# A change to a kernel

A Trainium2 kernel in Tile. Each change is traced through the code before it is run; then its result is given, and at the end why.

## The inputs

From the reference program:

~~~python
D_MODEL = 1024
BATCH = 1
SEQ = 256
DEPTH = 2
MIX_W = D_MODEL // 4
N_BRANCH = 4
CHUNK = 64
EPS = 1e-6
ROPE_BASE = 10000.0
CONV_K = 4
RET_HEADS = 4
RET_DK = MIX_W // RET_HEADS
RET_DV = MIX_W // RET_HEADS
SSD_HEADS = 4
SSD_P = MIX_W // SSD_HEADS
SSD_N = 128
SSD_GROUPS = 2
SSD_CONV_CH = MIX_W + 2 * SSD_GROUPS * SSD_N
GLA_HEADS = 4
GLA_DK = MIX_W // (2 * GLA_HEADS)
GLA_DV = MIX_W // GLA_HEADS
GLA_RANK = 16
GLA_TAU = 16.0
ML_HEADS = 4
ML_DK = MIX_W // ML_HEADS
ML_DV = MIX_W // ML_HEADS
D_FF = 2816
N_EXPERTS = 8
TOP_K = 2
EXPERT_FF = 2816
IN_SIZES = (
    MIX_W, MIX_W, MIX_W, MIX_W,
    MIX_W, SSD_CONV_CH, SSD_HEADS,
    GLA_HEADS * GLA_DK, GLA_HEADS * GLA_DK, MIX_W, MIX_W, GLA_RANK,
    2 * MIX_W, MIX_W, MIX_W, ML_HEADS, ML_HEADS,
    N_BRANCH * D_MODEL,
)
IN_COLS = sum(IN_SIZES)
Q_BLOCK = 128
NEG_INF = -1e30
MLA_HEADS = 8
QK_NOPE = 64
QK_ROPE = 32
V_HEAD = 64
Q_LORA = 256
KV_LORA = 128
ROPE_THETA = 10000.0
POOL_GROUPS = 4
def setup_inputs(seed=0):
    out = dict(first_inputs(seed))
    for name, value in second_inputs(seed + 1).items():
        if name != "x":
            out[name + "_2"] = value
    return out
def setup_inputs(seed=0):
    import zlib
    import numpy as np
    out = dict(_drawn_inputs(seed))
    spreads = {}
    factors = {'ret_norm_g': 4.864,
     'gla_norm_g': 2.789,
     'ml_conv_b': 3.07,
     'ml_b_i': 64.0,
     'ml_norm_g': 8.0,
     'g_cq_2': 5.71,
     'g_ckv_2': 3.471}
    for name, (base, spread) in spreads.items():
        noise = np.random.default_rng([zlib.crc32(name.encode()), seed]).standard_normal(out[name].shape)
        drawn = base * np.exp(spread * noise) if base else spread * noise
        out[name] = jnp.asarray(drawn.astype(out[name].dtype))
    for name, factor in factors.items():
        out[name] = (out[name] * factor).astype(out[name].dtype)
    return out
~~~

## The kernel

This version passes the check below. Parts that the changes do not touch are left out, as marked.

~~~python
from contextlib import ExitStack, contextmanager
import numpy as np
import concourse.bass as bass
import concourse.tile as tile
from concourse import mybir
F32 = mybir.dt.float32
F32R = mybir.dt.float32r
I32 = mybir.dt.int32
AF = mybir.ActivationFunctionType
ALU = mybir.AluOpType
AX = mybir.AxisListType
PSUM = bass.MemoryType.PSUM
D = 1024
S = 256
KD = D // 128
FF = 2816
NE = 8
EPS = 1e-6
NEG = -1e30
KH = 2
K2 = KH // 2
def const_tables():
# ... lines 23 to 33 left out
    ang = (t.astype(np.float32)[None, :] * np.tile(inv.astype(np.float32), 4)[:, None]).astype(np.float32)
# ... lines 35 to 59 left out
CBASE = ["U", "L", "ones", "before", "iota1"]
CONE = ["caus", "mneg", "qcos", "qsin", "kcos", "ksin", "gsub", "gblk", "hmask", "bmask"]
CTWO = ["mcos", "msin", "rcnt"]
def pack(parts):
    off, cols, n = {}, [], 0
    for name, a in parts:
        a = np.asarray(a)
        if a.shape[0] < 128:
            a = np.concatenate([a, np.zeros((128 - a.shape[0], a.shape[1]), a.dtype)], 0)
        off[name] = (n, a.shape[1])
        n += a.shape[1]
        cols.append(a)
    return np.ascontiguousarray(np.concatenate(cols, 1)), off
def fm(v):
    return np.ascontiguousarray(v.reshape(-1, 128).T)
def bc(v):
    return np.broadcast_to(v.reshape(1, -1), (128, v.size))
GAINS = [("mix_norm_g", 0), ("mix_norm_g", 1), ("ffn_norm_g", 0), ("ffn_norm_g", 1), ("final_norm_g", None),
# ... lines 78 to 100 left out
class Net:
    def __init__(self, ctx, tc, A, offs, stop=None):
        self.tc, self.nc, self.A, self.offs, self.stop = tc, tc.nc, A, offs, stop
        nc = tc.nc
        self.const = ctx.enter_context(tc.tile_pool(name="const", bufs=1))
        self.wp = ctx.enter_context(tc.tile_pool(name="wp", bufs=1))
        self.act = ctx.enter_context(tc.tile_pool(name="act", bufs=1))
        self.ps = ctx.enter_context(tc.tile_pool(name="ps", bufs=4, space=PSUM))
        lead = self.const.tile([128, A["lead"].shape[1]], F32, name="lead")
        self.x = [self.const.tile([128, D], F32, name=f"x{t}") for t in range(2)]
        self.xss = self.new_ss()
        self.cb = self.const.tile([128, A["cbase"].shape[1]], F32, name="cbase")
# ... lines 113 to 125 left out
        self.cone = self.const.tile([128, 1], F32, name="cone1")
        nc.vector.memset(self.cone, 1.0)
    def mm(self, name="mm"):
        return self.ps.tile([128, 512], F32, tag="mm", name=name)
    def sm(self, name="sm"):
        return self.ps.tile([128, 512], F32, tag="sm", name=name)
    def wload(self, src, width=512):
        nc = self.nc
        srcs = src if isinstance(src, list) else [src]
        k = srcs[0].shape[0] // 128
        n = sum(a.shape[1] for a in srcs)
        out = []
        with self.prio(WPRIO):
            raw = self.wp.tile([128, RAWCOLS], F32, tag="raw", name="raw", bufs=RAWBUFS)
            rv = raw[:, :k * n].rearrange("p (k c) -> p k c", k=k)
            c = 0
            for a in srcs:
                nc.sync.dma_start(rv[:, :, c:c + a.shape[1]], a.rearrange("(k p) c -> p k c", p=128))
                c += a.shape[1]
            for kk in range(k):
                row = []
                for c in range(0, n, width):
                    m = min(width, n - c)
                    hi = self.wp.tile([128, 512], F32R, tag="whi", name="whi", bufs=SPBUFS)
                    lo = self.wp.tile([128, 512], F32R, tag="wlo", name="wlo", bufs=SPBUFS)
                    self.split(hi[:, :m], lo[:, :m], rv[:, kk, c:c + m])
                    row.append((hi, lo))
                out.append(row)
        return out
    @contextmanager
    def prio(self, p):
        old = self.tc.cur_priority
        self.tc.cur_priority = p
        yield
        self.tc.cur_priority = old
    def mm3(self, out, a, b, start, stop):
        mm = self.nc.tensor.matmul
        mm(out, a[0], b[0], start=start, stop=False)
        mm(out, a[1], b[0], start=False, stop=False)
        mm(out, a[0], b[1], start=False, stop=stop)
    def split(self, hi, lo, src, scale=None):
        nc = self.nc
        if scale is None:
            nc.scalar.copy(hi, src)
            nc.vector.tensor_tensor(lo, src, hi.bitcast(F32), ALU.subtract)
        else:
            nc.scalar.activation(hi, src, AF.Copy, scale=scale)
            nc.vector.scalar_tensor_tensor(lo, src, scale, hi.bitcast(F32), ALU.mult, ALU.subtract)
    def rstd(self, ss, inv_n, pool, tag, mul=1.0):
        nc = self.nc
        n = ss.shape[-1]
        v, y, u, z = [pool.tile([128, n], F32, tag="rs" + tag + a, name="rs" + a, bufs=2) for a in "vyuz"]
# ... lines 178 to 190 left out
    def gain(self, src):
        g = self.T([128, D], "gain")
        with self.prio(CPRIO):
            self.nc.sync.dma_start(g, src.partition_broadcast(128))
        return g
    def sumsq(self, src, ss, junk):
        self.nc.scalar.activation(junk[:, :src.shape[-1]], src, AF.Square, accum_out=ss)
    def sq_half(self, src, ss, c, scale=1.0):
        junk = self.act.tile([128, 512], F32, tag="junk", name="junk", bufs=2)
        self.nc.scalar.activation(junk, src, AF.Square, scale=scale, accum_out=ss[:, c:c + 1])
    def new_ss(self):
        return [self.act.tile([128, 2], F32, tag=f"xss{t}", name="xss", bufs=2) for t in range(2)]
    def rstd_of(self, ss):
        s = self.act.tile([128, 1], F32, tag="nss", name="nss", bufs=2)
        self.tt(s, ss[:, 0:1], ss[:, 1:2], ALU.add)
        return self.rstd(s, 1.0 / D, self.act, "n")
    def norm_begin(self, g):
        self.ng = g
        self.nhT = [self.act.tile([128, KD, S], F32R, tag=f"hT{i}", name=f"hT{i}") for i in range(2)]
    def norm_tile(self, t):
        nc, hT, g = self.nc, self.nhT, self.ng
        ts = slice(t * 128, (t + 1) * 128)
        for q in range(0, KD, 4):
            p = self.sm("pT")
            for k in range(4):
                nc.tensor.transpose(p[:, k * 128:(k + 1) * 128], self.x[t][:, (q + k) * 128:(q + k + 1) * 128],
                                    self.ident)
            for k in range(4):
                self.split(hT[0][:, q + k, ts], hT[1][:, q + k, ts], p[:, k * 128:(k + 1) * 128],
                           g[:, q + k:q + k + 1])
    def norm_scale(self, rs=None, feat=True):
        nc = self.nc
        rr = self.act.tile([128, 4], F32, tag="rr", name="rr", bufs=2)
        if rs is None:
            s = self.act.tile([128, 2], F32, tag="nss2", name="nss2", bufs=2)
# ... lines 226 to 230 left out
        if feat:
            rb = self.act.tile([128, S], F32, tag="rb", name="rb", bufs=2)
            dg = self.act.tile([128, S], F32, tag="dg", name="dg")
# ... lines 234 to 242 left out
    def keep_t(self, out, p, t):
        self.nc.scalar.activation(out, p, AF.Copy, scale=self.r[t])
    def keep_f(self, out, p):
        n = p.shape[-1] // S
        rb = self.rb[:p.shape[0]]
        if n == 1:
            self.tt(out, p, rb, ALU.mult)
        else:
            self.tt(out.rearrange("p (a s) -> p a s", a=n), p.rearrange("p (a s) -> p a s", a=n),
                    rb.unsqueeze(1).to_broadcast([p.shape[0], n, S]), ALU.mult)
    def to_T(self, hT, h, t, n, scale=None):
        nc = self.nc
        for q in range(0, n, 4):
            m = min(4, n - q)
            p = self.sm("pT")
            for k in range(m):
                nc.tensor.transpose(p[:, k * 128:(k + 1) * 128], h[:, (q + k) * 128:(q + k + 1) * 128], self.ident)
            pv = p[:, :m * 128].rearrange("p (k i) -> p k i", k=m)
            self.split(hT[0][:, q:q + m, t * 128:(t + 1) * 128], hT[1][:, q:q + m, t * 128:(t + 1) * 128], pv,
                       scale)
    def tok(self, hT, k, t):
        return (hT[0][:, k, t * 128:(t + 1) * 128], hT[1][:, k, t * 128:(t + 1) * 128])
    def gemm(self, hT, src, parts, by_tile=False):
        nc = self.nc
        nK = src.shape[0] // 128
        outs = []
        for p in parts:
            if p[0] == "t":
                outs.append([self.mm(), self.mm()])
            else:
                outs.append(None)
        nf = sum(p[0] == "f" for p in parts)
        fb = self.fb = [self.mm() for _ in range((nf + 1) // 2)]
        j = 0
        for i, p in enumerate(parts):
            if p[0] == "f":
                outs[i] = fb[j // 2][:, (j % 2) * S:(j % 2 + 1) * S]
                j += 1
        if by_tile:
            ws = [self.wload(src[k0 * 128:(k0 + KH) * 128, :]) for k0 in range(0, nK, KH)]
            for t in range(2):
                for k in range(nK):
                    hi, lo = ws[k // KH][k % KH][0]
                    for p, o in zip(parts, outs):
                        cs = slice(p[1], p[1] + p[2])
                        self.mm3(o[t][:, :p[2]], self.tok(hT, k, t), (hi[:, cs], lo[:, cs]), k == 0, k == nK - 1)
            return outs
        for k0 in range(0, nK, KH):
            nk = min(KH, nK - k0)
            w = self.wload(src[k0 * 128:(k0 + nk) * 128, :])
            self.gemm_half(hT, w, k0, nk, nK, parts, outs)
        return outs
    def gemm_half(self, hT, w, k0, nk, nK, parts, outs):
        for kk in range(nk):
            k = k0 + kk
            hi, lo = w[kk][0]
            st, sp = k == 0, k == nK - 1
            jf = 0
            for p, o in zip(parts, outs):
                if p[0] == "t":
                    c0, n = p[1], p[2]
                    for t in range(2):
                        self.mm3(o[t][:, :n], self.tok(hT, k, t),
                                 (hi[:, c0:c0 + n], lo[:, c0:c0 + n]), st, sp)
                else:
                    self.mmf(o, p[1](hi), p[1](lo), hT, k, st and jf % 2 == 0, sp)
                    jf += 1
    def T(self, shape, tag, dt=F32, bufs=1):
        return self.mx.tile(shape, dt, tag=tag, name=tag, bufs=bufs)
    def slot(self, shape, name):
        return self.view(self.mx.tile([128, 512], F32, tag="slot", name=name, bufs=NSLOT), shape)
    def eslot(self, shape, name):
        return self.view(self.mx.tile([128, 512], F32, tag="eslot", name=name, bufs=NESLOT), shape)
    @staticmethod
    def view(t, shape):
        n = int(np.prod(shape[1:]))
        v = t[:shape[0], :n]
        if len(shape) == 3:
            return v.rearrange("p (a b) -> p a b", a=shape[1])
        if len(shape) == 4:
            return v.rearrange("p (a b c) -> p a b c", a=shape[1], b=shape[2])
        return v
    def P(self, name):
        o, w = self.offs[self.pp_name][name + str(self.layer)]
        return self.pp[:, o:o + w]
    def half(self, name):
        o, w = self.offs[self.pp_name][name + str(self.layer)]
        o -= self.offs[self.pp_name]["ssd_conv_b" + str(self.layer)][0]
        return self.convh[:, o:o + w]
    def tt(self, out, a, b, op):
        self.nc.vector.tensor_tensor(out, a, b, op)
    def silu2(self, out, src):
        self.nc.scalar.activation(out, src, AF.Tanh, scale=0.5)
        self.nc.vector.scalar_tensor_tensor(out, out, 1.0, src, ALU.add, ALU.mult)
    def log_sig_parts(self, z, tag, scale=1.0):
        nc = self.nc
        shp = list(z.shape)
        m0, e, ln = [self.T(shp, tag + n) for n in "mel"]
        nc.vector.tensor_scalar(m0, z, 0.0, scale, ALU.min, ALU.mult)
        nc.scalar.activation(e, z, AF.Abs)
        nc.scalar.activation(e, e, AF.Exp, scale=-1.0)
        nc.scalar.activation(ln, e, AF.Ln, bias=self.cone[:, 0:1])
        return m0, e, ln
    def conv_silu(self, src, w, b, taps, out):
        nc = self.nc
        acc = self.T([128, S], "cva", bufs=2)
        sg = self.T([128, S], "cvs", bufs=2)
        nc.scalar.activation(acc, src, AF.Identity, bias=b, scale=w[:, taps - 1:taps])
        for s in range(1, taps):
            nc.vector.scalar_tensor_tensor(acc[:, s:], src[:, :S - s], w[:, taps - 1 - s:taps - s],
                                           acc[:, s:], ALU.mult, ALU.add)
        nc.scalar.activation(sg, acc, AF.Tanh)
        nc.vector.scalar_tensor_tensor(out, sg, 1.0, acc, ALU.add, ALU.mult)
    def head_out(self, o, gate, g, tag, add=0.0):
        nc = self.nc
        sq = self.slot([128, 8, 64], "hsq")
        ss = self.T([128, 8], "hss", bufs=2)
        y = self.slot([128, 8, 64], "hy")
        o8 = o.rearrange("p (a d) -> p a d", d=64)
        nc.scalar.activation(sq, o8, AF.Square)
        nc.vector.tensor_reduce(ss, sq, AX.X, ALU.add)
        r = self.rstd(ss, 1.0 / 64, self.mx, "h", 0.5)
        self.tt(y, o8, r.unsqueeze(2).to_broadcast([128, 8, 64]), ALU.mult)
        yf = y.rearrange("p a d -> p (a d)")
        nc.vector.scalar_tensor_tensor(yf, gate, add, yf, ALU.add, ALU.mult)
        return self.br_T(y.rearrange("p (t a) d -> p t (a d)", t=2), g, 2, tag)
    def br_T(self, y, g, n, tag):
        nc = self.nc
        hl = [self.T([128, n, S], f"{tag}{i}", F32R) for i in range(2)]
        for q in range(0, n, 2):
            p = self.sm("pT")
            for k in range(2):
                for t in range(2):
                    nc.tensor.transpose(p[:, k * S + t * 128:k * S + t * 128 + 128],
                                        y[:, t, (q + k) * 128:(q + k + 1) * 128], self.ident)
            if g is None:
                pv = p.rearrange("p (k s) -> p k s", k=2)
                self.split(hl[0][:, q:q + 2, :], hl[1][:, q:q + 2, :], pv)
            else:
                for k in range(2):
                    self.split(hl[0][:, q + k, :], hl[1][:, q + k, :], p[:, k * S:(k + 1) * S],
                               g[:, q + k:q + k + 1])
        return hl
    def retention(self, qk, vg):
        nc, K = self.nc, self.K
# ... lines 388 to 447 left out
    def ssd(self, szp, xb, bcp, dt):
# ... lines 449 to 463 left out
        R = [self.slot([128, 4, 128], "sR") for _ in range(2)]
# ... lines 465 to 487 left out
        for blk in range(3):
# ... lines 489 to 494 left out
            G = self.slot([128, 2, 2, 128], "sG")
# ... lines 496 to 513 left out
        for t in range(2):
            self.sumsq(y[:, t], ss[:, t:t + 1], sm_[t])
        r = self.rstd(ss, 1.0 / 1024, self.mx, "s", 0.5)
        for t in range(2):
            nc.vector.tensor_scalar(y[:, t], y[:, t], r[:, t:t + 1], None, ALU.mult)
        return self.br_T(y, self.P("ssd_norm_g"), 2, "ys")
    def gla(self, qp, kp, vg, gap):
        nc, K, C = self.nc, self.K, self.C
# ... lines 522 to 533 left out
        m0, _, ln = self.log_sig_parts(p[:, :S], "gl", 1.0 / 16)
# ... lines 535 to 545 left out
        kb = self.T([128, 7, 128], "gkb")
# ... lines 547 to 583 left out
        A = []
# ... lines 585 to 612 left out
    def mlstm(self, qkp, vo, lf, ip):
# ... lines 614 to 623 left out
        R = [self.slot([128, 4, 128], "mR") for _ in range(2)]
# ... lines 625 to 633 left out
        m = self.T([128, 2, 4], "mm_")
        mx = self.T([128, 3, 4], "mmx")
        nc.vector.tensor_copy(m.rearrange("p t h -> p (t h)"), pc[:, :8])
        mneg = K["mneg"].unsqueeze(1).to_broadcast([128, 4, 128])
        dms = []
        for blk in range(3):
# ... lines 640 to 645 left out
            else:
                nc.tensor.matmul(p, C["U"], R[blk // 2], start=True, stop=True)
                self.tt(dm, p.rearrange("p (h j) -> p h j", h=4), mneg, ALU.add)
            nc.vector.tensor_reduce(mx[:, blk], dm, AX.X, ALU.max)
            self.tt(m[:, (blk + 1) // 2], m[:, (blk + 1) // 2], mx[:, blk], ALU.max)
            dms.append(dm)
        nm = self.T([128, 2, 4], "mnm")
# ... lines 653 to 658 left out
        for t in range(2):
            nj = 128 * (t + 1)
            for par in range(2):
                p = self.sm()
                r0 = slice(64 * par, 64 * par + 64)
                for hh in range(2):
                    nc.tensor.matmul(p[:, hh * nj:hh * nj + nj], us[0][r0, hh, t * 128:t * 128 + 128], us[1][r0, hh, :nj],
                                     start=True, stop=True)
                pv = p[:, :2 * nj].rearrange("p (h j) -> p h j", h=2)
# ... lines 668 to 678 left out
        nc.scalar.activation(em, nm, AF.Exp)
        nc.vector.scalar_tensor_tensor(den, den, -1.0, den, ALU.mult, ALU.max)
        self.tt(den, den, em, ALU.max)
        nc.vector.reciprocal(den, den)
        sT = []
# ... lines 684 to 694 left out
        for h in range(4):
# ... lines 696 to 698 left out
            nc.tensor.matmul(o[:, os_], sT[2][:, h], v[1][:, hs], start=False, stop=True)
        hh = self.slot([128, 8, 64], "mh")
        self.tt(hh, o.rearrange("p (a d) -> p a d", d=64),
                den.rearrange("p t h -> p (t h)").unsqueeze(2).to_broadcast([128, 8, 64]), ALU.mult)
        return self.head_out(hh.rearrange("p a d -> p (a d)"), gate.rearrange("p t c -> p (t c)"),
                             self.P("ml_norm_g"), "ym", 1.0)
    def gates(self, wg):
        sig = []
        for c in range(2):
            o = self.gemm(self.hT, wg[:, c * 512:(c + 1) * 512], [("t", 0, 512)])[0]
            for t in range(2):
                g = self.T([128, 512], "gate", bufs=NGATE)
                self.nc.scalar.activation(g, o[t], AF.Tanh, scale=self.rh[t])
                sig.append(g)
        return sig
    def merge(self, sig, y, wbr, nk, merged, first, last):
        nc = self.nc
        ws = [self.wload(wbr[k0 * 128:(k0 + K2) * 128, :]) for k0 in range(0, nk, K2)]
        for t in range(2):
            for c in range(2):
                p = self.mm()
                for k in range(nk):
                    self.mm3(p, self.tok(y, k, t), ws[k // K2][k % K2][c], k == 0, k == nk - 1)
                g = sig[c * 2 + t]
                mt = merged[t][:, c * 512:(c + 1) * 512]
                if first:
                    nc.vector.scalar_tensor_tensor(mt, g, 1.0, p, ALU.add, ALU.mult)
                else:
                    nc.vector.scalar_tensor_tensor(g, g, 1.0, p, ALU.add, ALU.mult)
                    (nc.vector if last else nc.gpsimd).tensor_tensor(mt, mt, g, ALU.add)
# ... lines 729 to 732 left out
        def one(k, t, wt, cs=(0, 1)):
            for c in cs:
                self.mm3(ps[t][c], lhs(k, t), wt[0][c], k == 0, k == nK - 1)
        def row(k):
            return self.wload(w[k * 128:(k + 1) * 128, :])
# ... lines 738 to 752 left out
        def last(t, c):
            for k in range(tail, nK):
                one(k, t, ws[k - tail], (c,))
# ... lines 756 to 772 left out
    def adder(self, r=None):
        self.xss = self.new_ss()
        def done(t, c, p):
            xs = self.x[t][:, c * 512:(c + 1) * 512]
            if r is None:
                self.tt(xs, p, xs, ALU.add)
            else:
                self.nc.vector.scalar_tensor_tensor(xs, p, r[t], xs, ALU.mult, ALU.add)
            self.sq_half(xs, self.xss[t], c)
        return done
    def merged_out(self, merged, w, done, nxt, late):
        nc = self.nc
        mT = {}
        for t in range(2):
            for q in range(2):
                p = self.sm("pT")
                for k in range(4):
                    kk = q * 4 + k
                    nc.tensor.transpose(p[:, k * 128:(k + 1) * 128], merged[t][:, kk * 128:(kk + 1) * 128],
                                        self.ident)
                mT[t, q] = [self.eslot([128, 512], "mT").bitcast(F32R) for _ in range(2)]
                self.split(mT[t, q][0], mT[t, q][1], p, 0.5)
        ps = [[self.mm() for c in range(2)] for t in range(2)]
        def lhs(k, t):
            ks = slice(k % 4 * 128, k % 4 * 128 + 128)
            return mT[t, k // 4][0][:, ks], mT[t, k // 4][1][:, ks]
        self.accumulate(ps, lhs, w, done, nxt, late, HEAD)
    def mix1(self, l, nxt):
        nc, A = self.nc, self.A
        self.layer = l
        hT = self.hT
        W = A["w_in"][l]
        def blk(c0):
            return lambda w: w[:, c0:c0 + 128]
        self.load_consts(self.mx, CONE, "cone")
        self.convh = self.T([128, 50], "convh")
        o = self.offs["pone"][f"ssd_conv_b{l}"][0]
        nc.vector.tensor_scalar(self.convh, self.pp[:, o:o + 50], 0.5, None, ALU.mult)
        merged = [self.act.tile([128, D], F32, tag="h", name=f"mg{t}", bufs=2) for t in range(2)]
        y, sig = {}, {}
        def gates(n):
            sig[n] = self.gates(W[:, 3868 + n * 1024:3868 + (n + 1) * 1024])
        def merge(n, first=False):
            self.merge(sig[n], y[n], A["w_branch"][l, n], 2, merged, first, n == 0)
        gvg = self.gemm(hT, W[:, 2332:2844], [("t", 0, 512)], True)[0]
        gvgs = [self.eslot([128, 512], "gvgs") for _ in range(2)]
# ... lines 819 to 827 left out
        nc.scalar.copy(s12, p[:, :56].rearrange("p (t c) -> p t c", t=2))
        gq = self.T([128, S], "gq")
        gk = self.T([128, S], "gk")
        nc.vector.scalar_tensor_tensor(gq, o[1], 32.0 ** -0.5, self.rb, ALU.mult, ALU.mult)
        self.keep_f(gk, o[2])
        dt, lf, ip = self.small_logs([s12[:, t, 16:20] for t in range(2)], [s12[:, t, 20:28] for t in range(2)])
        y[2] = self.gla(gq, gk, gvgs, ga)
        self.gemm(hT, W[:, 2844:3356], [("f", blk(c)) for c in (0, 128, 256, 384)])
        mq = [self.eslot([128, 2, S], "mqr") for _ in range(2)]
        for i in range(2):
            self.keep_f(mq[i].rearrange("p a s -> p (a s)"), self.fb[i])
        ovo = self.gemm(hT, W[:, 3356:3868], [("t", 0, 512)])[0]
        vo = [self.eslot([128, 512], "mvo") for _ in range(2)]
        for t in range(2):
            self.keep_t(vo[t], ovo[t], t)
        y[3] = self.mlstm([mq[i // 2][:, i % 2] for i in range(4)], vo, lf, ip)
        gates(2)
        o = self.gemm(hT, W[:, 1024:1536], [("t", 0, 256), ("f", blk(256)), ("f", blk(384))])
# ... lines 846 to 869 left out
    def ffn(self, w1, w3, w2, done_of, nxt, late):
# ... lines 871 to 873 left out
        G = [self.T([128, FF // 128, S], f"G{i}", F32R) for i in range(2)]
# ... lines 875 to 887 left out
        for c0 in range(256, FF, 512):
            ps = [[self.mm(), self.sm()] for m in range(2)]
            for k0 in range(0, KD, KH):
                for m, w in enumerate((w1, w3)):
                    wt = self.wload(w[k0 * 128:(k0 + KH) * 128, c0:c0 + 512])
                    for kk in range(KH):
                        k = k0 + kk
                        hi, lo = wt[kk][0]
                        for b in range(4):
                            bs = slice(b * 128, b * 128 + 128)
# ... lines 898 to 906 left out
        py = [[self.mm() for c in range(2)] for t in range(2)]
        self.accumulate(py, lambda k, t: self.tok(G, k, t), w2, done_of(self.r), nxt, late)
    def mmf(self, o, wh, wl, hT, k, start, stop):
        mm = self.nc.tensor.matmul
        xh, xl = hT[0][:, k, :], hT[1][:, k, :]
        mm(o, wh, xh, start=start, stop=False, skip_group_check=True)
        mm(o, wl, xh, start=False, stop=False, skip_group_check=True)
        mm(o, wh, xl, start=False, stop=stop, skip_group_check=True)
    def ffn1(self, l, nxt):
        A = self.A
        self.ffn(A["ffn_w1"][0], A["ffn_w3"][0], A["ffn_w2"][0], self.adder, nxt, False)
    def swiglu(self, hT, w1, w3, w2, done):
        nc = self.nc
        G = [self.T([128, FF // 128, 128], f"G{i}", F32R, bufs=2) for i in range(2)]
        for c0 in range(0, FF, 512):
            n = min(512, FF - c0)
            ps = [self.mm() for m in range(2)]
            for k0 in range(0, KD, KH):
                for m, w in enumerate((w1, w3)):
                    wt = self.wload(w[k0 * 128:(k0 + KH) * 128, c0:c0 + n])
                    for kk in range(KH):
                        k = k0 + kk
                        hi, lo = wt[kk][0]
                        self.mm3(ps[m][:, :n], (hT[0][:, k], hT[1][:, k]), (hi[:, :n], lo[:, :n]),
                                 k == 0, k == KD - 1)
# ... lines 932 to 940 left out
        py = [[self.mm() for c in range(2)]]
        self.accumulate(py, lambda k, t: (G[0][:, k, :], G[1][:, k, :]), w2, done)
    def route(self, hT):
# ... lines 944 to 969 left out
        nc.vector.tensor_scalar(sel, sel, 1.5, None, ALU.is_lt)
        mx = self.T([128, 2], "lmx")
        nc.vector.tensor_reduce(mx, lg, AX.X, ALU.max)
        gate = self.T([128, 2, 8], "egate")
        self.tt(gate, lg, mx.unsqueeze(2).to_broadcast([128, 2, 8]), ALU.subtract)
        nc.scalar.activation(gate, gate, AF.Exp)
        self.tt(gate, gate, sel, ALU.mult)
        nc.vector.tensor_reduce(mx, gate, AX.X, ALU.add)
        nc.vector.reciprocal(mx, mx)
        self.tt(gate, gate, mx.unsqueeze(2).to_broadcast([128, 2, 8]), ALU.mult)
        p = self.sm()
        nc.tensor.matmul(p[:, 0:8], C["U"], sel[:, 0], start=True, stop=True)
# ... lines 982 to 987 left out
        cnt = self.T([128, 1], "cnt")
        nc.vector.tensor_reduce(cnt, p[:, 16:24], AX.X, ALU.max)
        ci = self.T([128, 1], "cnti", I32)
        nc.vector.tensor_copy(ci, cnt)
        return sel, gate, pos, ci
    def expert(self, e, base, hs, sel, gate, pos):
        nc, A = self.nc, self.A
        P = self.T([128, 2, 128], "oh", F32R, bufs=2)
        ps = pos
        if base:
            ps = self.T([128, 2, 8], "posb", bufs=2)
            nc.vector.tensor_scalar(ps, pos, -float(base), None, ALU.add)
        for t in range(2):
            nc.vector.tensor_scalar(P[:, t], self.C["iota1"], ps[:, t, e:e + 1], sel[:, t, e:e + 1],
                                    ALU.is_equal, ALU.mult)
        pP = self.sm("pT")
        for t in range(2):
            nc.tensor.transpose(pP[:, t * 128:t * 128 + 128], P[:, t].bitcast(F32), self.ident)
        PT = self.T([128, S], "ohT", F32R, bufs=2)
        nc.scalar.copy(PT, pP[:, :S])
        xg = self.T([128, D], "xg")
        for c in range(2):
            p = self.sm()
            cs = slice(c * 512, (c + 1) * 512)
            for t in range(2):
                for i in range(2):
                    nc.tensor.matmul(p, P[:, t], hs[t][i][:, cs], start=t + i == 0, stop=t + i == 2)
            nc.scalar.copy(xg[:, cs], p)
        gT = [self.T([128, KD, 128], f"xgT{i}", F32R) for i in range(2)]
        self.to_T(gT, xg, 0, KD)
        def done(_, c, py):
            yh = self.T([128, 512], "yeh", F32R)
            yl = self.T([128, 512], "yel", F32R)
            self.split(yh, yl, py)
            for t in range(2):
                p = self.sm()
                nc.tensor.matmul(p, PT[:, t * 128:t * 128 + 128], yh, start=True, stop=False)
                nc.tensor.matmul(p, PT[:, t * 128:t * 128 + 128], yl, start=False, stop=True)
                xs = self.x[t][:, c * 512:(c + 1) * 512]
                nc.vector.scalar_tensor_tensor(xs, p, gate[:, t, e:e + 1], xs, ALU.mult, ALU.add)
        self.swiglu(gT, A["moe_w1"][0, e], A["moe_w3"][0, e], A["moe_w2"][0, e], done)
    def moe(self, l):
# ... lines 1030 to 1033 left out
        for t in range(2):
            f = self.act.tile([128, D], F32, tag="h", name="h", bufs=2)
            h.append([self.T([128, D], f"hs{i}", F32R, bufs=2) for i in range(2)])
            nc.vector.scalar_tensor_tensor(f, self.x[t], self.r[t], g, ALU.mult, ALU.mult)
            self.split(h[t][0], h[t][1], f)
        for e in range(NE):
            self.expert(e, 0, h, sel, gate, pos)
        if OVERFLOW:
            with tc.If(nc.values_load(ci[0:1, 0:1], min_val=0, max_val=S) > CAP):
                for e in range(NE):
                    self.expert(e, 128, h, sel, gate, pos)
    def mla(self, cin, l):
        nc, A = self.nc, self.A
        K = self.K
        wq = [self.wload(A["w_uq"][l, k * 128:(k + 1) * 128, :], 384)[0] for k in range(2)]
        wkv = self.wload(A["w_ukv"][l])[0]
        cq = self.slot([128, 2, 256], "cq")
        ckv = self.slot([128, 2, 128], "ckv")
        ss = self.T([128, 4], "css")
        for t in range(2):
            self.sumsq(cin[t][:, :256], ss[:, t:t + 1], cq[:, t])
            self.sumsq(cin[t][:, 256:384], ss[:, 2 + t:3 + t], ckv[:, t])
        nc.vector.tensor_scalar(ss[:, 2:4], ss[:, 2:4], 2.0, None, ALU.mult)
        r = self.rstd(ss, 1.0 / 256, self.mx, "c")
        for t in range(2):
            nc.vector.tensor_scalar(cq[:, t], cin[t][:, :256], r[:, t:t + 1], None, ALU.mult)
            nc.vector.tensor_scalar(ckv[:, t], cin[t][:, 256:384], r[:, 2 + t:3 + t], None, ALU.mult)
        gq, gk = self.P("g_cq"), self.P("g_ckv")
        cqT = self.br_T(cq, gq, 2, "ycT")
        ckT = [self.T([128, S], f"ckT{i}", F32R) for i in range(2)]
        p = self.sm("pT")
        for t in range(2):
            nc.tensor.transpose(p[:, t * 128:t * 128 + 128], ckv[:, t], self.ident)
        self.split(ckT[0], ckT[1], p[:, :S], gk[:, 0:1])
        cos = K["mcos"].rearrange("p (t d) -> p t d", t=2)
        sin = K["msin"].rearrange("p (t d) -> p t d", t=2)
        def rope(dst, src, t, n):
            shp = [128, n, 16]
            c = cos[:, t].unsqueeze(1).to_broadcast(shp)
            s = sin[:, t].unsqueeze(1).to_broadcast(shp)
            w = self.T([128, 4, 4, 16], "rp", bufs=2)
            self.tt(w[:, 0, :n], src[:, :, 0:16], c, ALU.mult)
            self.tt(w[:, 1, :n], src[:, :, 16:32], s, ALU.mult)
            self.tt(w[:, 2, :n], src[:, :, 16:32], c, ALU.mult)
            self.tt(w[:, 3, :n], src[:, :, 0:16], s, ALU.mult)
            self.tt(dst[:, :, 0:16], w[:, 0, :n], w[:, 1, :n], ALU.subtract)
            self.tt(dst[:, :, 16:32], w[:, 2, :n], w[:, 3, :n], ALU.add)
        qT, kT, v = {}, {}, [self.slot([128, 8, 64], "mlv") for _ in range(2)]
        for t in range(2):
            kr = self.T([128, 1, 32], "krr", bufs=2)
            rope(kr, cin[t][:, 384:416].unsqueeze(1), t, 1)
            for hh in range(2):
                q = self.slot([128, 4, 96], "mq")
                kk = self.slot([128, 4, 96], "mk")
                p = self.sm()
                for k in range(2):
                    hi, lo = wq[k][hh]
                    self.mm3(p[:, :384], self.tok(cqT, k, t), (hi[:, :384], lo[:, :384]), k == 0, k == 1)
                nc.scalar.copy(q, p[:, :384].rearrange("p (h d) -> p h d", d=96))
                p = self.sm()
                tk = slice(t * 128, t * 128 + 128)
                self.mm3(p, (ckT[0][:, tk], ckT[1][:, tk]), wkv[hh], True, True)
                pv = p.rearrange("p (h d) -> p h d", d=128)
                nc.scalar.copy(kk[:, :, :64], pv[:, :, :64])
                nc.scalar.copy(v[t][:, 4 * hh:4 * hh + 4], pv[:, :, 64:])
                rope(q[:, :, 64:], q[:, :, 64:], t, 4)
                nc.gpsimd.tensor_copy(kk[:, :, 64:], kr.to_broadcast([128, 4, 32]))
                for dst, src in ((qT, q), (kT, kk)):
                    p = self.sm("pT")
                    for h in range(4):
                        nc.tensor.transpose(p[:96, h * 128:h * 128 + 128], src[:, h], self.ident)
                    d = dst[t, hh] = self.slot([96, 4, 128], "mT")
                    nc.scalar.copy(d, p[:96].rearrange("p (h i) -> p h i", h=4))
        scale = 96.0 ** -0.5
        mx = self.T([128, 2, 8], "smx")
        sums = self.T([128, 2, 8], "ssum")
        pT = {}
        for t in range(2):
            nj = 128 * (t + 1)
            per = 512 // nj
            for h0 in range(0, 8, per):
                p = self.sm()
                pv = p.rearrange("p (h j) -> p h j", h=per)
                for h in range(per):
                    for jt in range(t + 1):
                        hd = h0 + h
                        nc.tensor.matmul(pv[:, h, jt * 128:jt * 128 + 128], qT[t, hd // 4][:, hd % 4],
                                         kT[jt, hd // 4][:, hd % 4], start=True, stop=jt < t)
                    nc.tensor.matmul(pv[:, h, nj - 128:], self.mrow[:, 0:128], self.mrow[:, 128:256],
                                     start=False, stop=True)
                nc.vector.tensor_reduce(mx[:, t, h0:h0 + per], pv, AX.X, ALU.max)
                nc.vector.tensor_scalar(mx[:, t, h0:h0 + per], mx[:, t, h0:h0 + per], -scale, None, ALU.mult)
                pr = self.slot([128, 512], "prob")
                for h in range(per):
                    hd = h0 + h
                    nc.scalar.activation(pr[:, h * nj:h * nj + nj], pv[:, h], AF.Exp, bias=mx[:, t, hd:hd + 1],
                                         scale=scale, accum_out=sums[:, t, hd:hd + 1])
                pp = self.sm("pT")
                for a in range(4):
                    nc.tensor.transpose(pp[:, a * 128:a * 128 + 128], pr[:, a * 128:a * 128 + 128], self.ident)
                ppT = self.slot([128, 4, 128], "ppT")
                nc.scalar.copy(ppT.rearrange("p a i -> p (a i)"), pp)
                for a in range(4):
                    pT[t, h0 + a * 128 // nj, (a * 128 % nj) // 128] = ppT[:, a]
        nc.vector.reciprocal(sums, sums)
        yl = []
        for t in range(2):
            y = self.slot([128, 8, 64], "ya")
            o = self.sm("mlo")
            for h in range(8):
                for jt in range(t + 1):
                    nc.tensor.matmul(o[:, h * 64:h * 64 + 64], pT[t, h, jt], v[jt][:, h], start=jt == 0, stop=jt == t)
            self.tt(y, o.rearrange("p (h d) -> p h d", h=8), sums[:, t].unsqueeze(2).to_broadcast([128, 8, 64]),
                    ALU.mult)
            yl.append(y)
        yT = [self.T([128, 4, S], f"yaT{i}", F32R) for i in range(2)]
        for t in range(2):
            self.to_T(yT, yl[t].rearrange("p h d -> p (h d)"), t, 4)
        return yT
    def pool(self, z):
        nc, K = self.nc, self.K
        W = 16 + S
        acc = self.slot([128, 2, S], "zacc")
        zs = []
        for b in range(2):
            zp = self.slot([128, W], "zp")
            nc.vector.memset(zp[:, :16], 0.0)
            self.tt(zp[:, 16:], z[:, b], self.rb, ALU.mult)
            zs.append(zp)
        for b in range(2):
            lvl = zs[b]
            n = 2 if b == 0 else 4
            for i in range(n):
                w = 1 << i
                nx = self.slot([128, W], "zl")
                nc.vector.memset(nx[:, :16], 0.0)
                self.tt(nx[:, 16:], lvl[:, 16:], lvl[:, 16 - w:W - w], ALU.add)
                lvl = nx
                if i == n - 2:
                    nc.vector.tensor_copy(acc[:64, b], nx[:64, 16:])
                if i == n - 1:
                    nc.vector.tensor_copy(acc[64:, b], nx[64:, 16:])
        self.tt(acc, acc, K["rcnt"].rearrange("p (b s) -> p b s", b=2), ALU.mult)
        for b in range(2):
            self.tt(acc[:, b], acc[:, b], zs[b][:, 16:], ALU.subtract)
        bd = self.T([128, 2, 128], "pbd")
        nc.vector.memset(bd, 0.0)
        pw = self.P("pool_w").rearrange("p (b d) -> p b d", b=2)
        nc.vector.tensor_copy(bd[:64, :, :64], pw[:64])
        nc.vector.tensor_copy(bd[64:, :, 64:], pw[64:])
        y = [self.T([128, 2, S], f"yb{i}", F32R) for i in range(2)]
        p = self.sm()
        for b in range(2):
            nc.tensor.matmul(p[:, b * S:b * S + S], bd[:, b], acc[:, b], start=True, stop=True)
        for b in range(2):
            self.split(y[0][:, b], y[1][:, b], p[:, b * S:b * S + S], self.P("pool_scale")[:, b:b + 1])
        return y
    def sgu(self, u, v):
# ... lines 1192 to 1194 left out
        for t in range(2):
            self.sumsq(v[:, t], ss[:, t:t + 1], vn[:, t])
        r = self.rstd(ss, 1.0 / 256, self.mx, "g")
        for t in range(2):
            nc.vector.scalar_tensor_tensor(vn[:, t], v[:, t], r[:, t:t + 1], self.P("g_sgu"), ALU.mult, ALU.mult)
# ... lines 1200 to 1208 left out
        for t in range(2):
            for g in range(4):
                gs = slice(g * 64, g * 64 + 64)
                nc.vector.scalar_tensor_tensor(y[:, t, gs], p[:, t * 256 + g * 64:t * 256 + g * 64 + 64],
                                               self.P("sgu_b")[:, g:g + 1], u[:, t, gs], ALU.add, ALU.mult)
        return self.br_T(y, None, 2, "ycT")
    def convb(self, b, c, x):
        nc = self.nc
        z = self.slot([128, 2, S], "cz")
        acc = self.slot([128, 2, S], "cacc")
        self.tt(z, c, x, ALU.mult)
        w = self.P("conv_w").rearrange("p (b k) -> p b k", k=3)
        y = [self.T([128, 2, S], f"yd{i}", F32R) for i in range(2)]
        for i in range(2):
            nc.vector.tensor_scalar(acc[:, i], z[:, i], w[:, i, 2:3], None, ALU.mult)
            for s in (1, 2):
                nc.vector.scalar_tensor_tensor(acc[:, i, s:], z[:, i, :S - s], w[:, i, 2 - s:3 - s], acc[:, i, s:],
                                               ALU.mult, ALU.add)
        self.tt(acc, acc, b, ALU.mult)
        self.split(y[0], y[1], acc)
        return y
    def post_norm(self, g, last=False, r=None):
        nc = self.nc
        f = [self.act.tile([128, D], F32, tag="h", name=f"pn{t}", bufs=2) for t in range(2)]
# ... lines 1233 to 1251 left out
                        self.sq_half(xs, self.xss[t], c)
        return done
    def mix2(self, l, nxt):
        nc, A = self.nc, self.A
        self.layer = l
        hT = self.hT
        W = A["w_in_2"][l]
        def blk(c0):
            return lambda w: w[:, c0:c0 + 128]
        merged = [self.act.tile([128, D], F32, tag="h", name=f"mg{t}", bufs=2) for t in range(2)]
        y = {}
        br = {0: ("w_br_a", 4), 1: ("w_br_b", 2), 2: ("w_br_c", 2), 3: ("w_br_d", 2)}
        sig = {}
        def gates(n):
            sig[n] = self.gates(W[:, 1952 + n * 1024:1952 + (n + 1) * 1024])
        def merge(n, first=False):
            w, nk = br[n]
            self.merge(sig[n], y[n], A[w][l], nk, merged, first, n == 0)
        o = self.gemm(hT, W[:, 0:416], [("t", 0, 416)], True)[0]
        cin = [self.eslot([128, 416], "cin") for _ in range(2)]
        for t in range(2):
            self.keep_t(cin[t], o[t][:, :416], t)
        o = self.gemm(hT, W[:, 416:928], [("t", 256, 256), ("f", blk(0)), ("f", blk(128))])
        su = self.eslot([128, 2, 256], "su")
        sv = self.eslot([128, 2, 256], "sv")
        for t in range(2):
            self.keep_t(su[:, t], o[0][t][:, :256], t)
        y[1] = self.pool(self.fb[0].rearrange("p (b s) -> p b s", b=2))
        o = self.gemm(hT, W[:, 928:1440], [("t", 0, 256), ("f", blk(256)), ("f", blk(384))])
        for t in range(2):
            self.keep_t(sv[:, t], o[0][t][:, :256], t)
        cb = self.eslot([128, 2, S], "cvb")
        self.keep_f(cb.rearrange("p b s -> p (b s)"), self.fb[0])
        y[2] = self.sgu(su, sv)
        self.gemm(hT, W[:, 1440:1952], [("f", blk(c)) for c in (0, 128, 256, 384)])
        cc = self.eslot([128, 2, S], "cvc")
        self.keep_f(cc.rearrange("p b s -> p (b s)"), self.fb[0])
        rb2 = self.rb.unsqueeze(1).to_broadcast([128, 2, S])
        nc.gpsimd.tensor_tensor(cc, cc, rb2, ALU.mult)
        y[3] = self.convb(cb, cc, self.fb[1].rearrange("p (b s) -> p b s", b=2))
        y[0] = self.mla(cin, l)
        for n in (1, 2, 3, 0):
            gates(n)
            merge(n, n == 1)
        self.merged_out(merged, A["w_out_2"][l], self.post_norm(self.gain(A["g_post_mix"][l])), nxt, True)
    def ffn2(self, l, nxt):
        A = self.A
        g = self.gain(A["g_post_ffn"][l])
        self.ffn(A["w_ffn_gate"][l], A["w_ffn_up"][l], A["w_ffn_down"][l],
                 lambda r: self.post_norm(g, nxt is None and self.stop is None, r), nxt, True)
    def load_consts(self, pool, names, key):
        t = pool.tile([128, self.A[key].shape[1]], F32, name=key)
        self.nc.sync.dma_start(t, self.A[key])
        self.K = {n: t[:, self.offs[key][n][0]:sum(self.offs[key][n])] for n in names}
    def load_params(self, pool, key):
        self.pp = pool.tile([128, self.A[key].shape[1]], F32, name=key)
        self.nc.sync.dma_start(self.pp, self.A[key])
        self.pp_name = key
    def phase(self, name, f, *a):
        with self.tc.tile_pool(name=name, bufs=1) as self.mx:
            f(*a)
        return self.stop == name
    def finish(self):
        for t in range(2):
            self.nc.sync.dma_start(self.A["out"][t * 128:(t + 1) * 128, :], self.x[t])
    def first(self):
        tc, nc = self.tc, self.nc
        with tc.tile_pool(name="one", bufs=1) as pool:
            self.load_params(pool, "pone")
            L = self.L
            if self.phase("mix1_0", self.mix1, 0, L["ffn_norm_g0"]) or self.phase("ffn1_0", self.ffn1, 0,
                                                                                L["mix_norm_g1"]):
                return True
            if self.phase("mix1_1", self.mix1, 1, L["ffn_norm_g1"]) or self.phase("moe", self.moe, 1):
                return True
        return False
# ... lines 1328 to 1356 left out
    def second(self):
        with self.tc.tile_pool(name="two", bufs=1) as pool:
            self.load_params(pool, "ptwo")
            self.load_consts(pool, CTWO, "ctwo")
            self.mrow = pool.tile([1, 256], F32, name="mrow")
# ... lines 1362 to 1364 left out
            L = self.L
# ... lines 1366 to 1378 left out
                return self.finish()
            if self.phase("final", self.final_norm):
                return self.finish()
        self.second()
        if self.stop is not None:
            self.finish()
OVERFLOW = True
CAP = 128
RAWCOLS = 512 * KH
NSLOT = 12
NESLOT = 8
NGATE = 4
NPD = 4
RAWBUFS = 8
SPBUFS = 8
WPRIO = 5
XPRIO = -100000
CPRIO = -1
TAIL = 3
LATE = 4
HEAD = 3
_W = ["w_in", "w_branch", "w_out", "ffn_w1", "ffn_w3", "ffn_w2", "moe_w1", "moe_w3", "moe_w2", "mix_norm_g",
      "ffn_norm_g", "final_norm_g"]
# ... lines 1402 to 1426 left out
def build(tc, aps, offs, names, stop=None, only2=False):
    with ExitStack() as ctx:
        A = {k: aps[k] for k in ("lead", "cbase", "cone", "ctwo", "pone", "ptwo", "x", "out")}
        A.update({k: aps[v] for k, v in names.items()})
        net = Net(ctx, tc, A, offs, stop)
        net.only2 = only2
        net.run()
def kernel(**inputs):
# ... lines 1435 to 1439 left out
    for n, a in arr.items():
        feed[f"in_{n}"] = a
        aps[n] = nc.dram_tensor(f"in_{n}", a.shape, mybir.dt.from_np(a.dtype), kind="ExternalInput").ap()
    aps["out"] = nc.dram_tensor("out_x", (S, D), F32, kind="ExternalOutput").ap()
# ... lines 1444 to 1448 left out
~~~

## The check

Each version is built for the chip and then run in the instruction-level simulator with its race detector on. The run must end, and the outputs must be finite and agree with the reference within bounds. A version can fail by a data race, a semaphore race, a deadlock, NaN or inf, wrong values, a read of memory that it has not written, or a refusal by the build. The simulator fills memory that was never written with NaN and refuses most reads of bytes that still belong to an earlier tile. Tile gives a tile its slot at its first write; tiles of one tag take their slots in the order in which the code first writes them, while other ready work may be reordered; a deadlock over slots is found when the kernel is built. The race detector takes semaphore waits and drains, with what follows from them, as order. Queue order serves between TensorE's matmuls and transposes, except in the row-tile case below; on another engine it does not order a compute instruction's write after an earlier compute instruction's read, whatever the distance. It also counts as data races, when nothing orders them, two engines on one PSUM bank and 32-partition quadrant, reads included; two matmuls from different row tiles of one tiling mode into one bank and quadrant; and two Pool instructions in which different Q7 cores both read or both write the same 16 partitions, the cores being counted from each operand's start partition. A wait on an engine's compute instruction covers its earlier compute instructions. Most reads of SBUF or PSUM bytes last written under another tensor's name are refused, padding included.

## Change 1, to the kernel above

~~~diff
--- before.py
+++ after.py
@@ -311,6 +311,8 @@
         return self.mx.tile(shape, dt, tag=tag, name=tag, bufs=bufs)
     def slot(self, shape, name):
         return self.view(self.mx.tile([128, 512], F32, tag="slot", name=name, bufs=NSLOT), shape)
+    def mslot(self, shape, name):
+        return self.view(self.mx.tile([128, 512], F32, tag="mslot", name=name, bufs=NMSLOT), shape)
     def eslot(self, shape, name):
         return self.view(self.mx.tile([128, 512], F32, tag="eslot", name=name, bufs=NESLOT), shape)
     @staticmethod
@@ -1047,8 +1049,8 @@
         K = self.K
         wq = [self.wload(A["w_uq"][l, k * 128:(k + 1) * 128, :], 384)[0] for k in range(2)]
         wkv = self.wload(A["w_ukv"][l])[0]
-        cq = self.slot([128, 2, 256], "cq")
-        ckv = self.slot([128, 2, 128], "ckv")
+        cq = self.mslot([128, 2, 256], "cq")
+        ckv = self.mslot([128, 2, 128], "ckv")
         ss = self.T([128, 4], "css")
         for t in range(2):
             self.sumsq(cin[t][:, :256], ss[:, t:t + 1], cq[:, t])
@@ -1078,13 +1080,13 @@
             self.tt(w[:, 3, :n], src[:, :, 0:16], s, ALU.mult)
             self.tt(dst[:, :, 0:16], w[:, 0, :n], w[:, 1, :n], ALU.subtract)
             self.tt(dst[:, :, 16:32], w[:, 2, :n], w[:, 3, :n], ALU.add)
-        qT, kT, v = {}, {}, [self.slot([128, 8, 64], "mlv") for _ in range(2)]
+        qT, kT, v = {}, {}, [self.mslot([128, 8, 64], "mlv") for _ in range(2)]
         for t in range(2):
             kr = self.T([128, 1, 32], "krr", bufs=2)
             rope(kr, cin[t][:, 384:416].unsqueeze(1), t, 1)
             for hh in range(2):
-                q = self.slot([128, 4, 96], "mq")
-                kk = self.slot([128, 4, 96], "mk")
+                q = self.mslot([128, 4, 96], "mq")
+                kk = self.mslot([128, 4, 96], "mk")
                 p = self.sm()
                 for k in range(2):
                     hi, lo = wq[k][hh]
@@ -1102,7 +1104,7 @@
                     p = self.sm("pT")
                     for h in range(4):
                         nc.tensor.transpose(p[:96, h * 128:h * 128 + 128], src[:, h], self.ident)
-                    d = dst[t, hh] = self.slot([96, 4, 128], "mT")
+                    d = dst[t, hh] = self.mslot([96, 4, 128], "mT")
                     nc.scalar.copy(d, p[:96].rearrange("p (h i) -> p h i", h=4))
         scale = 96.0 ** -0.5
         mx = self.T([128, 2, 8], "smx")
@@ -1123,7 +1125,7 @@
                                      start=False, stop=True)
                 nc.vector.tensor_reduce(mx[:, t, h0:h0 + per], pv, AX.X, ALU.max)
                 nc.vector.tensor_scalar(mx[:, t, h0:h0 + per], mx[:, t, h0:h0 + per], -scale, None, ALU.mult)
-                pr = self.slot([128, 512], "prob")
+                pr = self.mslot([128, 512], "prob")
                 for h in range(per):
                     hd = h0 + h
                     nc.scalar.activation(pr[:, h * nj:h * nj + nj], pv[:, h], AF.Exp, bias=mx[:, t, hd:hd + 1],
@@ -1131,14 +1133,14 @@
                 pp = self.sm("pT")
                 for a in range(4):
                     nc.tensor.transpose(pp[:, a * 128:a * 128 + 128], pr[:, a * 128:a * 128 + 128], self.ident)
-                ppT = self.slot([128, 4, 128], "ppT")
+                ppT = self.mslot([128, 4, 128], "ppT")
                 nc.scalar.copy(ppT.rearrange("p a i -> p (a i)"), pp)
                 for a in range(4):
                     pT[t, h0 + a * 128 // nj, (a * 128 % nj) // 128] = ppT[:, a]
         nc.vector.reciprocal(sums, sums)
         yl = []
         for t in range(2):
-            y = self.slot([128, 8, 64], "ya")
+            y = self.mslot([128, 8, 64], "ya")
             o = self.sm("mlo")
             for h in range(8):
                 for jt in range(t + 1):
@@ -1277,6 +1279,7 @@
         for t in range(2):
             self.keep_t(su[:, t], o[0][t][:, :256], t)
         y[1] = self.pool(self.fb[0].rearrange("p (b s) -> p b s", b=2))
+        y[0] = self.mla(cin, l)
         o = self.gemm(hT, W[:, 928:1440], [("t", 0, 256), ("f", blk(256)), ("f", blk(384))])
         for t in range(2):
             self.keep_t(sv[:, t], o[0][t][:, :256], t)
@@ -1289,7 +1292,6 @@
         rb2 = self.rb.unsqueeze(1).to_broadcast([128, 2, S])
         nc.gpsimd.tensor_tensor(cc, cc, rb2, ALU.mult)
         y[3] = self.convb(cb, cc, self.fb[1].rearrange("p (b s) -> p b s", b=2))
-        y[0] = self.mla(cin, l)
         for n in (1, 2, 3, 0):
             gates(n)
             merge(n, n == 1)
@@ -1387,6 +1389,7 @@
 RAWCOLS = 512 * KH
 NSLOT = 12
 NESLOT = 8
+NMSLOT = 14
 NGATE = 4
 NPD = 4
 RAWBUFS = 8
~~~

### Trace

1. The hunks, in order.
 - `mslot` is added: tag "mslot" in `self.mx`, [128, 512] F32, `bufs=NMSLOT`.
 - In `mla`, `cq`, `ckv`, `mlv`, `mq`, `mk`, `mT`, `prob`, `ppT` and `ya` move from tag "slot" to "mslot". Shapes and indices stay.
 - In `mix2`, `y[0] = self.mla(cin, l)` moves from after `convb` to after `pool`, before the gemm on columns 928:1440.
 - `NMSLOT = 14` is added. `NSLOT = 12` stays.

2. Names and views. `mslot` goes through `view` as `slot` does. The largest request is 8·64 = 512 floats or 4·128 = 512, so each fits 2048 bytes. [96, 4, 128] takes `t[:96, :512]`. `NMSLOT` is a module global, read only at call time. No name is missing.

3. Do the bytes that `mla` reads exist at its new place? `cin` is written by `self.keep_t(cin[t], o[t][:, :416], t)` before the 416:928 gemm. `K` holds CTWO and `mrow` is filled in `second`; neither is produced by the moved-over blocks. `mla` does not read `sv`, `cb` or `cc`. Every source precedes the first read.

4. Does `mla` disturb `self.fb` or the PSUM tiles? `pool(self.fb[0])` has already been traced, and `mla` assigns no `fb`. The 416:928 gemm holds two "t" tiles and one fb tile, 3 of 4 "mm" slots, and their readers `keep_t` and `pool` come earlier. `mla` requests only `self.sm` tiles. Later `fb` reads follow their own gemms. This closes.

5. Are 14 mslots enough? Writes go in code order.
 - cq and ckv make 2. Trip (0,0) adds q, kk, v0, qT, kT for 7; trip (0,1) makes 11.
 - Trip (1,0): q, kk and v1 make 14. The next qT needs a release; cq and ckv were last read by the transposes into `cqT` and `ckT`, and earlier q and kk by theirs. Slots come free without any later tile of this tag.
 - After trip (1,1) the lasting ones are v (2) and qT/kT (8), 10 in all.
 - t=0, h0=0: prob 11, ppT 12. At h0=4, qT[0,0] and the first prob are released, so 9 + 1 + 2 = 12.
 - t=1: ppT grows from 2 to 6 while `hh`=0 operands are released after h0=2. With v (2), qT[1] (2), kT (4), ppT (2), the base is 10; h0=2 reaches at most 13. The last trip has 2 + 3 + 6 + 1 = 12.
 - The two `ya` come after every ppT write, when qT/kT and prob are free: 2 + 6 + 2 = 10.
 No wait forms a cycle here.

6. The tag "ycT" has `bufs=1` and is used both by `cqT` and by `sgu`'s result. In the new order `cqT` is last read by the q projections inside `mla`; `sgu` then writes its tile, which stays until `merge(2)`. The later tile waits only for earlier work. `yaT` is held until `merge(0)`, with its own tag, and nothing else takes it.

7. Weight slots: `wq` holds 4 whi/wlo pairs (768 columns in two widths of 384, for two k) and `wkv` 2, so 6 of 8. Their readers come before the next gemm's `wload`, and depend on `cqT`, `ckT` and sm tiles only. No cycle.

8. Operand legality. `nc.gpsimd.tensor_copy(kk[:, :, 64:], ...)` still writes SBUF. PE outputs stay in PSUM. Nothing changes engine.

9. Space. The new tag costs 14·2048 = 28672 bytes per partition on top of a "slot" tag still at 12, because `pool`, `sgu` and `convb` use it. This is large, so the question is whether the printed tiles alone leave room. All in bytes per partition, during a `mix2` phase:
 - wp: raw 8·4096 = 32768; whi 8·2048 = 16384; wlo 16384. Sum 65536.
 - act: hT0 and hT1, 8·256·4 = 8192 each, 16384; junk 2·2048 = 4096; "h" 2·4096 = 8192; rb 2·1024 = 2048; dg 1024. Sum 31744.
 - const: x 2·4096 = 8192; from cbase at least U and iota1, 2·512 = 1024. Sum 9216.
 - pool "two": ctwo has mcos 32, msin 32 and rcnt 512 floats, 2304; mrow 1024; ptwo has at least pool_w 128 and g_sgu 256 floats, for each of two layers, 3072. Sum 6400.
 Those four give 112896.

10. The mix2 pool itself.
 - slot 12·2048 = 24576; eslot 8·2048 = 16384; gate 4·2048 = 8192; gain 4096: 53248.
 - ycT0/1 4096; yb0/1 4096; yd0/1 4096; yaT0/1 2·4096 = 8192; ckT0/1 2048; rp 2·1024 = 2048; pbd 1024: 25600.
 Sum 78848. Before the change the printed minimum is 112896 + 78848 = 191744 bytes, about 187.3 KiB.

11. Against the limit: the Trainium skill's SBUF page gives 224 KiB active less 16 KiB for DMA descriptor scratch, about 208 KiB = 212992 bytes. The old minimum leaves 21248 bytes. With mslot the minimum is 191744 + 28672 = 220416 bytes, 7424 over. `lead`, the rest of cbase, the rest of ptwo and the small statistics tiles only raise it.

12. Can any of these share space? const, wp and act are entered on the outer `ctx`; "two" encloses the phase; `self.mx` is open for all of `mix2`. Tags within a pool have their own slots. The early placement of `mla` returns none of the reserved tag to another. The left-out lines of `__init__`, `post_norm`, `sgu` and `second` can add tiles but cannot remove the printed ones.

13. Weighing: the data flow, slot counts and moved reads all hold. The fault is the SBUF total in the `mix2` phase, met while the kernel is being built, on every schedule. The forecast is a build refusal for lack of space. The remaining doubt is the exact usable size: the full 224 KiB would be 229376 bytes, above this minimum, though the unprinted tiles take part of that.

Verdict before the run: the build refuses it (chance of passing: 14 in 100).

### Result

The version was refused by the build.

~~~text
ValueError: Not enough space for pool "mix2_0" with 105.9375 kb per partition, max_allocated=0 in MemoryType.SB. There was 90.59375 kb per partition left
  Pool allocated at kernel.py:1313
  line 1448, in kernel: build(tc, aps, offs, names)
  line 1431, in build: with ExitStack() as ctx:
~~~

## Trying a fix

Steps 9 to 11 found it: pool "mix2_0" asks for 105.9375 KiB with 90.59375 left, 15.34375 short, through `mslot` at 14 beside `slot` at 12. Eight 2 KiB slots must go: two from `NMSLOT`, six from `slot`, in the second network only, because `mix1` uses it too.

~~~diff
--- before.py
+++ after.py
@@ -311,5 +311,6 @@
         return self.mx.tile(shape, dt, tag=tag, name=tag, bufs=bufs)
     def slot(self, shape, name):
-        return self.view(self.mx.tile([128, 512], F32, tag="slot", name=name, bufs=NSLOT), shape)
+        n = NSLOT2 if self.pp_name == "ptwo" else NSLOT
+        return self.view(self.mx.tile([128, 512], F32, tag="slot", name=name, bufs=n), shape)
     def mslot(self, shape, name):
         return self.view(self.mx.tile([128, 512], F32, tag="mslot", name=name, bufs=NMSLOT), shape)
@@ -1390,5 +1391,6 @@
 NSLOT = 12
 NESLOT = 8
-NMSLOT = 14
+NMSLOT = 12
+NSLOT2 = 6
 NGATE = 4
 NPD = 4
~~~

The pool falls by 16 KiB to 89.9375, under 90.59375. `mla` needs at most 11 slots, since `ppT` can take the slot of its transposed `prob`, and 12 served it before. `pool` needs 5: two `zp`, `zacc` and two `zl`; `convb` needs 2. The left-out lines of `sgu` may take more than `vn` and `y`, but likely not more than 6. A pass is likely. Chance of passing: 88 in 100.

The patched version passed the check.

The pass confirms that 16 KiB less lets the pool fit, and that 12 and 6 slots build without a deadlock (not run on a chip). The patch cures the fault for the check; some tiles may wait sooner for a slot. "two from `NMSLOT`, six from `slot`" is a choice: three and five also give eight, untried. The forecast guessed at left-out lines of `sgu`; the pass shows only that 6 slots suffice.

## Why change 1 failed

A pool reserves every tag's buffers together, whatever their lifetimes, and the sum must fit in what the outer pools leave. The code and the message show this rule. Before the change the tiles of `mla` shared the tag "slot" with those of `pool`, `sgu` and `convb`, so one set of 12 buffers served them all. The message names the phase's `tile_pool` as the place where the pool was opened; its traceback runs through `with ExitStack() as ctx:` and not through `net.run()`, so the refusal came when that block was left, after the code had been traced.

On a chip. The build refuses this version, so no program exists and nothing reaches a chip.

The trace in hindsight. The forecast was right. Steps 9 to 11 decided it, with a lower bound built from printed tiles. Step 10's 78848 bytes for the old pool is 77 KiB, 960 bytes under the 77.9375 KiB that the message implies; step 11's overshoot of 7424 bytes is likewise a floor for the real 15712. The result settles that the version does not fit, which step 13 left in some doubt; the message does not print the whole usable size. It reports only the lack of space, so it bears out neither the slot counts of step 5 nor the weight slots of step 7. The patched version passed with `mla` at its new place and 12 slots in place of 14, so the order of the work and the weight slots hold there; a count of 14 was never run.

To carry over. When a change gives some tiles a tag of their own while the old tag keeps its buffer count, add buffers times size of the new tag to the pool, and compare the sum with what the enclosing pools leave.
